# A change to a kernel

A Trainium2 kernel in Tile for eight cores. Each change is traced through the code before it is run; then its result is given, and at the end why.

## The inputs

From the reference program:

~~~python
D_MODEL = 1024
BATCH = 1
SEQ = 2048
DEPTH = 1
SSM_HEADS = 16
SSM_HEAD_DIM = 64
SSM_INNER = SSM_HEADS * SSM_HEAD_DIM
SSM_GROUPS = 4
SSM_HEADS_PER_GROUP = SSM_HEADS // SSM_GROUPS
SSM_STATE = 128
SSM_CONV = 4
SSM_CHUNK = 128
SSM_CONV_DIM = SSM_INNER + 2 * SSM_GROUPS * SSM_STATE
ATTN_HEAD_DIM = 64
ATTN_SLOTS = 8
ATTN_PATTERNS = ((128, 1), (512, 4), (2048, 16))
ATTN_GROUPS = len(ATTN_PATTERNS)
ATTN_Q_WIDTH = ATTN_GROUPS * ATTN_SLOTS * ATTN_HEAD_DIM
ATTN_KV_WIDTH = ATTN_SLOTS * ATTN_HEAD_DIM
ATTN_BLOCK = 128
SC_WIDTH = 512
SC_CONV = 3
N_BRANCH = 3
NORM_EPS = 1e-6
SPLITS = (
    SSM_INNER,
    SSM_CONV_DIM,
    SSM_HEADS,
    ATTN_Q_WIDTH,
    ATTN_KV_WIDTH,
    ATTN_KV_WIDTH,
    ATTN_KV_WIDTH,
    SC_WIDTH,
    SC_WIDTH,
    SC_WIDTH,
    SC_WIDTH,
    N_BRANCH * D_MODEL,
)
IN_WIDTH = sum(SPLITS)
SPLIT_OFFSETS = tuple(int(o) for o in np.cumsum(SPLITS)[:-1])
kernel_name = "hybrid_ssd_dilated_attn_shortconv"
def setup_float32(seed: int = 0) -> dict:
    key = jax.random.key(0)
    ks = jax.random.split(key, 16)
    def nrm(k, shape, scale):
        return jax.random.normal(k, shape, jnp.float32) * scale
    x = nrm(ks[0], (BATCH, SEQ, D_MODEL), 1.0)
    norm_pre = 1.0 + nrm(ks[1], (DEPTH, D_MODEL), 0.05)
    norm_post = 1.0 + nrm(ks[2], (DEPTH, D_MODEL), 0.05)
    w_in = nrm(ks[3], (DEPTH, D_MODEL, IN_WIDTH), D_MODEL ** -0.5)
    ssm_conv_w = nrm(ks[4], (DEPTH, SSM_CONV, SSM_CONV_DIM), SSM_CONV ** -0.5)
    ssm_conv_b = nrm(ks[5], (DEPTH, SSM_CONV_DIM), 0.01)
    dt0 = jnp.exp(jax.random.uniform(ks[6], (DEPTH, SSM_HEADS), jnp.float32,
                                     math.log(1e-3), math.log(1e-1)))
    dt_bias = dt0 + jnp.log(-jnp.expm1(-dt0))
    a_log = jnp.log(jax.random.uniform(ks[7], (DEPTH, SSM_HEADS), jnp.float32, 1.0, 16.0))
    d_skip = 1.0 + nrm(ks[8], (DEPTH, SSM_HEADS), 0.05)
    ssm_norm = 1.0 + nrm(ks[9], (DEPTH, SSM_INNER), 0.05)
    sc_conv_w = nrm(ks[10], (DEPTH, SC_CONV, SC_WIDTH), SC_CONV ** -0.5)
    p_ssm = nrm(ks[11], (DEPTH, SSM_INNER, D_MODEL), SSM_INNER ** -0.5)
    p_attn = nrm(ks[12], (DEPTH, ATTN_KV_WIDTH, D_MODEL), ATTN_KV_WIDTH ** -0.5)
    p_sc = nrm(ks[13], (DEPTH, SC_WIDTH, D_MODEL), SC_WIDTH ** -0.5)
    w_out = nrm(ks[14], (DEPTH, D_MODEL, D_MODEL), D_MODEL ** -0.5)
    return {"x": x, "norm_pre": norm_pre, "norm_post": norm_post, "w_in": w_in,
            "ssm_conv_w": ssm_conv_w, "ssm_conv_b": ssm_conv_b, "dt_bias": dt_bias,
            "a_log": a_log, "d_skip": d_skip, "ssm_norm": ssm_norm, "sc_conv_w": sc_conv_w,
            "p_ssm": p_ssm, "p_attn": p_attn, "p_sc": p_sc, "w_out": w_out}
def setup_float32(seed=0):
    import zlib
    import numpy as np
    out = dict(_drawn_inputs(seed))
    spreads = {}
    factors = {'ssm_conv_b': 6.037, 'd_skip': 9.164}
    for name, (base, spread) in spreads.items():
        noise = np.random.default_rng([zlib.crc32(name.encode()), seed]).standard_normal(out[name].shape)
        drawn = base * np.exp(spread * noise) if base else spread * noise
        out[name] = __import__('jax').numpy.asarray(drawn.astype(out[name].dtype))
    for name, factor in factors.items():
        out[name] = (out[name] * factor).astype(out[name].dtype)
    return out
def setup_inputs():
    return {k: jnp.asarray(v).astype(jnp.bfloat16) for k, v in setup_float32(0).items()}
~~~

## The kernel

This version passes the check below. Parts that the changes do not touch are left out, as marked.

~~~python
from concourse import mybir
import concourse.bass as bass
from concourse.libnrt import PhysicalAddress, get_dma_mask_from_physical, logical_to_physical_core_id
BF = mybir.dt.bfloat16
F = mybir.dt.float32
ACT = mybir.ActivationFunctionType
OP = mybir.AluOpType
AX = mybir.AxisListType
G = [list(range(8))]
NEG = -1.0e30
EPS = 1e-6
def input_shard_spec():
    return {}
def kernel(tc, ins, outs):
# ... lines 15 to 17 left out
    w_in = ins["w_in"]
    pid = nc.sync.partition_id()
    from contextlib import ExitStack
    es = ExitStack()
    with es:
        cp = es.enter_context(tc.sbuf_pool(name="const", bufs=1))
        big = es.enter_context(tc.sbuf_pool(name="big", bufs=1))
        wk = es.enter_context(tc.sbuf_pool(name="wk", bufs=1))
        ps = es.enter_context(tc.psum_pool(name="ps", bufs=1))
        def bank(tag, bufs, dt=F, cols=512):
            return ps.tile([128, cols], dt, name="ps_" + tag, tag=tag, bufs=bufs)
        bA = lambda dt=F, cols=512: bank("A", 3, dt, cols)
        bB = lambda dt=F, cols=512: bank("B", 3, dt, cols)
        bC = lambda dt=F, cols=512: bank("C", 2, dt, cols)
        def after(a, b, sync=False):
            cls = mybir.DependencyClass.Sync if sync else mybir.DependencyClass.NoSync
            tc.add_manual_dep(a.ins, b.ins.name, mybir.DependencyInfo(cls, mybir.DependencyReason.DATA), reason="order")
            return a
        prev_mm = [None]
        def chain(i):
            if prev_mm[0] is not None:
                after(i, prev_mm[0])
            prev_mm[0] = i
            return i
        def mm(*a, **k):
            return chain(nc.tensor.matmul(*a, **k))
# ... lines 44 to 55 stand in the diff
        wms = []
        def load_wm(i):
            t = big.tile([128, 8, 512], BF, name="wm", tag="wm", bufs=2)
            wms.append(t)
            return nc.sync.dma_start(out=t[:], in_=wi[:, :, 8208 + 512 * i:8208 + 512 * (i + 1)])
        bco = (pid % 2) * 512 + (pid // 2) * 128
        p128 = [0 + pid * 128, 1024 + pid * 128, 2048 + bco]
# ... lines 63 to 65 left out
        def load_w(t, gate=None):
            if t < 3:
                d = [nc.sync.dma_start(out=w1[:, :, t * 128:(t + 1) * 128], in_=wi[:, :, bass.ds(p128[t], 128)])]
            else:
                j = t - 3
                c0 = t * 128
                d = [nc.sync.dma_start(out=w1[:, :, c0:c0 + 64], in_=wi[:, :, bass.ds(lo[j] + pid * 64, 64)]),
                     nc.sync.dma_start(out=w1[:, :, c0 + 64:c0 + 128], in_=wi[:, :, bass.ds(hi[j] + pid * 64, 64)])]
            if gate is not None:
                for i in d:
# ... lines 76 to 82 stand in the diff
        nc.scalar.dma_start(out=hp[:, 0, :], in_=ins["dt_bias"][0:1, :].to_broadcast([128, 16]))
        nc.scalar.dma_start(out=hp[:, 1, :], in_=ins["a_log"][0:1, :].to_broadcast([128, 16]))
        prow = cp.tile([128, 128], BF, name="prow")
        nc.vector.memset(prow[:], 0.0)
        nc.scalar.dma_start(out=prow[8:16, :], in_=ins["ssm_norm"][0].rearrange("(k p) -> k p", p=128))
        cw = ins["ssm_conv_w"][0]
        cbias = ins["ssm_conv_b"]
        gbco = (apid % 2) * 512 + (apid // 2) * 128
        for i, o in enumerate((apid * 128, 1024 + gbco)):
            nc.scalar.dma_start(out=prow[16 + 5 * i:20 + 5 * i, :], in_=cw[:, bass.ds(o, 128)])
            nc.scalar.dma_start(out=prow[20 + 5 * i:21 + 5 * i, :], in_=cbias[:, bass.ds(o, 128)])
        nc.scalar.dma_start(out=prow[31:34, 64:128], in_=ins["sc_conv_w"][0][:, bass.ds(apid * 64, 64)])
        dsk2 = cp.tile([1, 2], BF, name="dsk2")
        nc.scalar.dma_start(out=dsk2[:], in_=ins["d_skip"][:, bass.ds(apid * 2, 2)])
        npost = cp.tile([128, 1024], BF, name="npost")
# ... lines 98 to 100 left out
        onesf = cp.tile([128, 128], F, name="onesf")
        tri = cp.tile([128, 128], F, name="tri")
        id2 = cp.tile([64, 32], BF, name="id2")
        mask1 = cp.tile([128, 256], BF, name="mask1")
        nc.vector.memset(onesf[:], 1.0)
        nc.vector.memset(onesb[:], 1.0)
        nc.gpsimd.affine_select(ident[:], onesb[:], pattern=[[1, 128]], compare_op=OP.is_equal, fill=0.0, base=0, channel_multiplier=-1)
        nc.gpsimd.affine_select(tri[:], onesf[:], pattern=[[1, 128]], compare_op=OP.is_ge, fill=0.0, base=0, channel_multiplier=-1)
        nc.vector.tensor_scalar(nident[:], ident[:], scalar1=-1.0, scalar2=None, op0=OP.mult)
        nc.vector.tensor_tensor(id2[:], in0=ident[0:64, 0:32], in1=ident[0:64, 32:64], op=OP.add)
        nc.vector.memset(mask1[:], 0.0)
        nc.gpsimd.affine_select(mask1[:, 0:128], mask1[:, 0:128], pattern=[[1, 128]], compare_op=OP.is_ge, fill=NEG, base=0, channel_multiplier=-1)
        nc.gpsimd.affine_select(mask1[:, 128:256], mask1[:, 128:256], pattern=[[-1, 128]], compare_op=OP.is_ge, fill=NEG, base=0, channel_multiplier=1)
        epsc = cp.tile([128, 3], F, name="epsc")
        nc.vector.memset(epsc[:, 0:1], EPS)
        nc.vector.memset(epsc[:, 1:2], 4 * EPS)
        nc.vector.memset(epsc[:, 2:3], 1.0)
        negh = cp.tile([128, 2], F, name="negh")
        nc.vector.memset(negh[:, 0:1], -0.5)
        nc.vector.memset(negh[:, 1:2], -1.0)
        npp = bB(BF, 1024)
# ... lines 122 to 142 stand in the diff
            tp = bA(BF, 1024)
            for k in range(8):
                tr(tp[:, k * 128:(k + 1) * 128], xn[:, k * 128:(k + 1) * 128], ident[:])
            tpv = tp[:].rearrange("p (k i t) -> p i k t", k=8, i=2)
            for i in range(2):
                hev.append(nc.vector.tensor_tensor(
                    hT[:, 2 * a + i], in0=tpv[:, i], in1=npc[:].unsqueeze(2).to_broadcast([128, 8, 64]), op=OP.mult))
        with tc.collective(replica_groups=G, shared_outs=[bigA[:, 4096 * u:4096 * (u + 1)] for u in range(4)], sems=4) as cc:
            for u in range(4):
                inc = cc.remote_dma_broadcast_einops(
                    bigA[:, 4096 * u:4096 * (u + 1)].rearrange("p (r f) -> p r f", r=8), hT[:, u].rearrange("p k t -> p (k t)"),
                    remote_sem=cc.sems[u], repeat="R p f -> S p R f")
            for u in range(4):
                cc.wait_inc(cc.sems[u], inc, acquire=[bigA[:, 4096 * u:4096 * (u + 1)]])
        pps = bB(BF, 1024)
        nc.vector.tensor_copy(prow[64:65, :].rearrange("o (h p) -> o h p", h=2), dsk2[0:1, :].unsqueeze(2).to_broadcast([1, 2, 64]))
# ... lines 159 to 178 left out
        with tc.collective(replica_groups=G, shared_outs=[plr[:]], sems=1) as cc:
            (rv,) = cc.sems
            inc = cc.remote_dma_broadcast_einops(plr[:], pl[:].rearrange("p s b a h -> p s (b a h)"), remote_sem=rv, rearrange="R p S f -> S p R f")
            trig_dt = cc.last_trigger
            cc.wait_inc(rv, inc, acquire=[plr[:]])
# ... lines 184 to 192 left out
        def merge_half(i, half, late=False):
            wm = wms[i]
            pt = bA()
            for q in range(2):
                c = half * 2 + q
                for k in range(8):
                    m = mm(pt[:, q * 256:(q + 1) * 256], wm[:, k, c * 128:(c + 1) * 128], hT[:, :, k, :], start=k == 0, stop=k == 7)
            dst = gt[:, i * 4 + half * 2:i * 4 + half * 2 + 2, :]
            pv = pt[:].rearrange("p (a b) -> p a b", a=2)
            if late:
                exps.append(after(nc.scalar.activation(dst, pv, ACT.Tanh, scale=0.5), exp_tab[0]))
            else:
                silu(dst, pv, ACT.Tanh, scale=0.5)
            return m
        m00 = merge_half(0, 0)
        m01 = merge_half(0, 1)
        for t in (XS, T4, T1, T2):
            load_w(t, m00)
        after(load_wm(1), m01, True)
# ... lines 212 to 217 stand in the diff
        def proj(t, u):
# ... lines 219 to 226 stand in the diff
        H = slice(64, 128)
        L = slice(0, 64)
        big4 = {}
        for nm in ("xs", "B", "C", "z"):
            big4[nm] = wk.tile([128, 2048], BF, name="f_" + nm, tag="f_" + nm)
# ... lines 232 to 241 stand in the diff
            for u in range(4):
                pt = proj(t, u)
                if ti == 0 and u == 0:
                    tr(pps[:, 0:128], prow[:], ident[:])
                    nc.vector.tensor_copy(pc[:], pps[:, 0:128])
                nc.scalar.copy(raw[:, 4 + 512 * u:4 + 512 * (u + 1)], pt[:])
                ca = wk.tile([128, 512], F, name="ca", tag="ca", bufs=2)
                nc.scalar.activation(ca[:], raw[:, 4 + 512 * u:4 + 512 * (u + 1)], ACT.Identity, scale=pc[:, pb + 3:pb + 4], bias=pc[:, pb + 4:pb + 5])
                for j in range(3):
                    nc.vector.scalar_tensor_tensor(ca[:], in0=raw[:, 1 + j + 512 * u:1 + j + 512 * (u + 1)], scalar=pc[:, pb + j:pb + j + 1], in1=ca[:], op0=OP.mult, op1=OP.add)
                silu(dst[:, S512(u)], ca[:])
            if ti == 0:
                with tc.collective(replica_groups=G, shared_outs=[bcd[:]], sems=1) as cc:
                    (rv,) = cc.sems
                    inc = cc.remote_dma_broadcast_einops(bcd[:], bcown[:], remote_sem=rv, repeat="R p f -> S R p f")
                    cc.wait_inc(rv, inc, acquire=[bcd[:]])
        grp = (pid // 2) * 2
        nc.sync.dma_start(out=BT[:], in_=bcd[bass.ds(grp, 1)].rearrange("o p f -> (o p) f"))
        nc.sync.dma_start(out=CT[:], in_=bcd[bass.ds(grp + 1, 1)].rearrange("o p f -> (o p) f"))
        qk = big.tile([128, 16384], BF, name="qk", tag="qk")
        qT = qk[:, 0:6144].rearrange("p (g t) -> p g t", g=3)
        kT = qk[:, 6144:8192]
        vT = qk[:, 8192:10240]
        vt = qk[:, 10240:16384].rearrange("p (b f) -> p b f", f=128)
# ... lines 266 to 272 stand in the diff
        after(nc.vector.memset(cu[H, 0:2], 0.0), hev[3])
        after(nc.vector.memset(kT[64:65, :], 1.0), hev[3])
        after(nc.gpsimd.memset(vt[:, :, 64:128], 1.0), trig_dt)
        def v8(ap):
            return ap.rearrange("p (s t) -> p s t", s=8)
        def t_unit(j, u):
            sl = S512(u)
            pt = proj(T1 + j, u)
            dst = (qT[L, 0, sl], qT[L, 1, sl], qT[L, 2, sl], kT[L, sl], vT[L, sl])[j]
# ... lines 282 to 284 left out
            if j == 3:
                nc.vector.tensor_copy(dst, pt[L, :])
            else:
                nc.scalar.copy(dst, pt[L, :])
            if j == 1:
                nc.vector.tensor_tensor(cu[H, 2 + 512 * u:2 + 512 * (u + 1)], in0=pt[H, :], in1=qT[H, 0, sl], op=OP.mult)
            elif j == 2:
                nc.vector.tensor_tensor(gss[H, sl], in0=pt[H, :], in1=gss[H, sl], op=OP.mult)
            elif j == 3:
                silu(gss[H, sl], pt[H, :])
            else:
                silu(gsa[H, sl], pt[H, :])
        dt32 = cp.tile([128, 16, 2], F, name="dt32")
        a32 = cp.tile([128, 16, 2], F, name="a32")
        ncs = cp.tile([128, 32], F, name="ncs")
        dec = cp.tile([128, 16, 2], F, name="dec")
        cdec = cp.tile([128, 32], F, name="cdec")
        cst = cp.tile([64, 128], BF, name="cst")
        plv = plr[:].rearrange("p (j s) (b a h) -> p s b a j h", s=2, b=2, a=2)
        for b, d in ((0, dt32), (1, a32)):
            dv = d[:].rearrange("p (a i j) h -> p a i j h", a=2, i=2)
# ... lines 306 to 315 stand in the diff
                c = 4 * q + i
                tr(tp[:, i * 128:(i + 1) * 128], xsT[:, c * 128:(c + 1) * 128], ident[:])
            nc.vector.tensor_tensor(
                xdt[:, 4 * q:4 * q + 4, :, :].rearrange("p c h d -> p (c h) d"), in0=tp[:, 0:512].rearrange("p (c d) -> p c d", d=64),
                in1=dt32[:, 4 * q:4 * q + 4, :].rearrange("p c h -> p (c h)").unsqueeze(2).to_broadcast([128, 8, 64]), op=OP.mult)
        def b_tr(q):
            tp = bB(BF, 1024)
# ... lines 323 to 325 left out
            nc.scalar.copy(Bt[:, 8 * q:8 * q + 8, :].rearrange("p c n -> p (c n)"), tp[:])
        v2v = vT.rearrange("p (n i r) -> p n r i", n=4, r=4)
        v3v = vT.rearrange("p (i r) -> p r i", r=16)
        def v_tr(g):
            tp = bB(BF, 1024)
            for b in range(16):
                src = (vT[L, b * 128:(b + 1) * 128], v2v[L, b // 4, b % 4, :], v3v[L, b, :])[g]
                tr(tp[:, b * 64:(b + 1) * 64], src, ident[0:64, 0:64])
            nc.scalar.copy(vt[:, g * 16:(g + 1) * 16, 0:64], tp[:].rearrange("p (b d) -> p b d", d=64))
        def short_conv(u):
            sl = S512(u)
            sa = wk.tile([128, 512], F, name="sa", tag="ca", bufs=2)
            nc.vector.tensor_scalar(sa[H, :], cu[H, 2 + 512 * u:2 + 512 * (u + 1)], scalar1=pc[H, 33:34], scalar2=None, op0=OP.mult)
            for j in range(2):
                nc.vector.scalar_tensor_tensor(sa[H, :], in0=cu[H, j + 512 * u:j + 512 * (u + 1)], scalar=pc[H, 31 + j:32 + j], in1=sa[H, :], op0=OP.mult, op1=OP.add)
            nc.gpsimd.tensor_tensor(tok(acsend, u, H), in0=v8(sa[H, :]), in1=v8(gss[H, sl]), op=OP.mult)
        q2v = qT[:, 1, :].rearrange("p (n i r) -> p n r i", n=4, r=4)
        k2v = kT.rearrange("p (m r) -> p r m", r=4)
        q2w = qT[:, 1, :].rearrange("p (m r) -> p r m", r=4)
# ... lines 345 to 356 stand in the diff
                steps.append((16 + n * 4 + r, q2v[L, n, r, :], k2v[L, r, max(0, n - 1) * 128:(n + 1) * 128], n == 0))
        for r in range(16):
            steps.append((32 + r, q3v[L, r, :], k3v[L, r, :], True))
        mstep_.append(mstep)
        def z_unit(u):
# ... lines 362 to 365 left out
        for half in range(2):
            m1l = merge_half(1, half)
        after(load_wm(3), m1l, True)
        for u in range(4):
# ... lines 370 to 380 stand in the diff
            xs_tr(u)
        csp = bB()
        a32f = a32[:].rearrange("p c h -> p (c h)")
        mm(csp[:, 0:32], tri[:], a32f, start=True, stop=True)
        mm(csp[:, 64:96], onesf[:], a32f, start=True, stop=True)
        mm(csp[0:32, 128:256], a32f, tri[:], start=True, stop=True)
        nc.vector.tensor_scalar(ncs[:], csp[:, 0:32], scalar1=-1.0, scalar2=None, op0=OP.mult)
        cstot = cp.tile([128, 32], F, name="cstot")
        nc.vector.tensor_copy(cstot[:], csp[:, 64:96])
        decf = dec[:].rearrange("p c h -> p (c h)")
        nc.vector.tensor_tensor(decf, in0=cstot[:], in1=ncs[:], op=OP.add)
        nc.vector.tensor_copy(cst[0:32, :], csp[0:32, 128:256])
# ... lines 393 to 402 stand in the diff
        wps = W2[:, 0:8192].rearrange("p (k d) -> p k d", k=8)
        wpac = W2[:, 8192:16384].rearrange("p (k d) -> p k d", k=8)
        wo = W2[:, 16384:24576].rearrange("p (k d) -> p k d", k=8)
        nc.sync.dma_start(out=wps[:], in_=ins["p_ssm"][0].rearrange("(k p) d -> p k d", p=128))
        mxb = cp.tile([128, 48], BF, name="mxb")
        R64 = slice(64, 65)
        nc.vector.tensor_scalar(mxb[:, 0:16], mx[:, 0:16], scalar1=-1.0, scalar2=None, op0=OP.mult)
        nc.vector.tensor_scalar(mxb[:, 16:32], mx[:, 16:32], scalar1=-1.0, scalar2=None, op0=OP.mult)
        nc.vector.tensor_scalar(mxb[:, 32:48], mx[:, 32:48], scalar1=-1.0, scalar2=None, op0=OP.mult)
        mtp = bB(BF, 1024)
# ... lines 413 to 424 left out
        for s in silus:
            after(lnexp, s)
        exp_tab.append(lnexp)
        def lx(i):
            exps.append(i)
            return after(i, lnexp)
        lx(nc.scalar.activation(decf, decf, ACT.Exp))
        lx(nc.scalar.activation(cdec[:], cstot[:], ACT.Exp))
        for q in range(4):
# ... lines 434 to 442 stand in the diff
                c = 4 * q + i
                mm(p[:, i * 128:(i + 1) * 128], BT[:, c * 128:(c + 1) * 128], CT[:, c * 128:(c + 1) * 128], start=True, stop=True)
            nc.scalar.copy(cb[:, 4 * q:4 * q + 4, :].rearrange("p c l -> p (c l)"), p[:])
        def u_group(q):
            up = bB()
            for i in range(4):
                c = 4 * q + i
                mm(up[:, i * 128:(i + 1) * 128], Bt[:, c, :], xdd[:, c, :, :].rearrange("p h d -> p (h d)"), start=True, stop=True)
            ub = wk.tile([128, 512], F, name="ub", tag="ub", bufs=3)
# ... lines 452 to 463 left out
        EC = {}
        yps = {}
        def ssm_a(pr):
# ... lines 467 to 471 left out
            E = wk.tile([128, 2, 2, 128], BF, name="E", tag="E", bufs=3)
            Cp = wk.tile([128, 2, 2, 128], BF, name="Cp", tag="Cp", bufs=3)
# ... lines 474 to 480 left out
            EC[pr] = (E, Cp)
        def ssm_b(pr):
            q = pr // 2
            if pr % 2 == 0:
                yps[q] = bC()
            yp = yps[q]
            E, Cp = EC[pr]
            for i in range(2):
                c = 2 * pr + i
                for h in range(2):
                    o = yp[64 * h:64 * h + 64, (c % 4) * 128:(c % 4 + 1) * 128]
                    mm(o, xdt[:, c, h, :], E[:, i, h, :], start=True, stop=c == 0)
                    if c > 0:
                        mm(o, Sb[:, c, h * 64:(h + 1) * 64], Cp[:, i, h, :], start=False, stop=True)
            if pr % 2 == 1:
                yt = wk.tile([128, 512], F, name="yt", tag="ca", bufs=2)
# ... lines 497 to 510 stand in the diff
            sx[0](nc.scalar.activation(dst, src, ACT.Exp, scale=0.125))
        def s3(q):
            sp = bB()
            for i in range(4):
                mm(sp[:, i * 128:(i + 1) * 128], k3v[K65, 4 * q + i, :], q3v[K65, 4 * q + i, :], start=True, stop=True)
            d = P3[:, 4 * q:4 * q + 4, :]
            pexp(d, sp[:].rearrange("p (a b) -> p a b", a=4))
            nc.gpsimd.affine_select(d, d, pattern=[[0, 4], [1, 128]], compare_op=OP.is_ge, fill=0.0, base=0, channel_multiplier=-1)
        def sblock(u, g):
            tiles = []
            for pr in range(2):
                sp = bB()
                Pt = Pall[g][:, u, pr]
                w = 256
                for i in range(2):
                    b = 2 * pr + i
# ... lines 527 to 552 left out
        def scores(u):
            pts[u] = (sblock(u, 0), sblock(u, 1))
# ... lines 555 to 580 left out
        def fill():
            if gates:
                i, half = gates.pop(0)
                m = merge_half(i, half, late=True)
                if half == 1 and i + 2 < 6:
                    after(load_wm(i + 2), m, True)
                if (i, half) == (3, 1):
                    after(nc.sync.dma_start(out=wpac[L], in_=ins["p_attn"][0].rearrange("(k p) d -> p k d", p=64)), m, True)
                    after(nc.sync.dma_start(out=wpac[H], in_=ins["p_sc"][0].rearrange("(k p) d -> p k d", p=64)), m, True)
        cb_group(0)
        cb_group(1)
        fill()
        cb_group(2)
        u_group(0)
        cb_group(3)
        u_group(1)
        fill()
        u_group(2)
# ... lines 599 to 628 stand in the diff
        def lx2(i):
            return after(i, lnexp2)
        sx[0] = lx2
        def gnorm(hf):
            ysq = wk.tile([128, 8, 128], BF, name="ysq", tag="mr", bufs=2)
            nc.vector.tensor_tensor(ysq[:], in0=yr[:, hf], in1=yr[:, hf], op=OP.mult)
            rsg = wk.tile([128, 4, 128], F, name="rsg", tag="ca", bufs=2)
            sp = bA()
            for g in range(4):
                for m in range(2):
                    mm(sp[:, g * 128:(g + 1) * 128], onesb[:], ysq[:, 2 * g + m, :], start=m == 0, stop=m == 1)
            rf = rsg[:].rearrange("p a b -> p (a b)")
            lx2(nc.scalar.activation(rf, sp[:], ACT.Ln, scale=1.0 / 256, bias=epsc[:, 0:1]))
            lx2(nc.scalar.activation(rf, rf, ACT.Exp, scale=-0.5))
            for k in range(8):
                nc.vector.scalar_tensor_tensor(yr[:, hf, k, :], in0=yr[:, hf, k, :], scalar=pc[:, 8 + k:9 + k], in1=rsg[:, k // 2, :], op0=OP.mult, op1=OP.mult)
        def tk(hf):
            return slice(128 * hf, 128 * hf + 128)
        def p_ssm(hf, dg):
            P0 = bA()
            for i in range(4):
                d = dg * 4 + i
                for k in range(8):
                    mm(P0[:, i * 128:(i + 1) * 128], wps[:, k, d * 128:d * 128 + 128], yr[:, hf, k, :], start=k == 0, stop=k == 7)
# ... lines 653 to 698 stand in the diff
                    phys = [logical_to_physical_core_id(arm.logical - rank + r, arm.node_id_4) for r in range(8)]
                    masks = [get_dma_mask_from_physical(p, phys[0]) for p in phys]
                    if rank:
                        dst = PhysicalAddress.from_phys(phys[0], node_id=arm.node_id_4)
                        cc.remote_dma(o[:, rank], fin, remote_sem=cc.sems[0], pid=dst.pnc, routing_id=dst.rid, dma_engine_mask=masks[rank])
# ... lines 704 to 733 stand in the diff
~~~

## The check

Each version is built for the chip and then run in the instruction-level simulator with its race detector on. The run must end, and the outputs must be finite and agree with the reference within bounds. A version can fail by a data race, a semaphore race, a deadlock, NaN or inf, wrong values, a read of memory that it has not written, or a refusal by the build. The simulator fills memory that was never written with NaN and refuses most reads of bytes that still belong to an earlier tile. Tile gives a tile its slot at its first write; tiles of one tag take their slots in the order in which the code first writes them, while other ready work may be reordered; a deadlock over slots is found when the kernel is built. The race detector takes semaphore waits and drains, with what follows from them, as order. Queue order serves between TensorE's matmuls and transposes, except in the row-tile case below; on another engine it does not order a compute instruction's write after an earlier compute instruction's read, whatever the distance. It also counts as data races, when nothing orders them, two engines on one PSUM bank and 32-partition quadrant, reads included; two matmuls from different row tiles of one tiling mode into one bank and quadrant; and two Pool instructions in which different Q7 cores both read or both write the same 16 partitions, the cores being counted from each operand's start partition. A wait on an engine's compute instruction covers its earlier compute instructions. Most reads of SBUF or PSUM bytes last written under another tensor's name are refused, padding included.

## Change 1, to the kernel above

~~~diff
--- before.py
+++ after.py
@@ -44,12 +44,14 @@
         def tr(*a):
             return chain(nc.tensor.transpose(*a))
         xt = cp.tile([128, 2, 1024], BF, name="xt")
+        wi = w_in[0].rearrange("(k p) c -> p k c", p=128)
+        wm0 = big.tile([128, 8, 512], BF, name="wm", tag="wm", bufs=2)
+        nc.scalar.dma_start(out=wm0[:, :, 0:256], in_=wi[:, :, 8208:8464])
         xv = x[0].rearrange("(q c) d -> q c d", c=512)
         for a in range(2):
             nc.sync.dma_start(out=xt[:, a, :], in_=xv[2 * a:2 * a + 2, bass.ds(pid * 64, 64), :])
         npr = cp.tile([8, 128], BF, name="npr")
         nc.scalar.dma_start(out=npr[:], in_=ins["norm_pre"][0].rearrange("(k p) -> k p", p=128))
-        wi = w_in[0].rearrange("(k p) c -> p k c", p=128)
         bigA = big.tile([128, 24576], BF, name="bigA", tag="bigA")
         w1 = bigA[:, 16384:24576].rearrange("p (k c) -> p k c", k=8)
         hall = bigA[:, 0:16384].rearrange("p (u r k t) -> p u r k t", u=4, r=8, k=8)
@@ -76,7 +78,8 @@
                     after(i, gate, True)
         wdt = cp.tile([128, 8, 16], BF, name="wdt")
         hp = cp.tile([128, 2, 16], BF, name="hp")
-        load_wm(0)
+        wms.append(wm0)
+        nc.sync.dma_start(out=wm0[:, :, 256:512], in_=wi[:, :, 8464:8720])
         nc.sync.dma_start(out=wdt[:], in_=wi[:, :, 3072:3088])
         load_w(TBC)
         apid = nc.scalar.partition_id()
@@ -122,21 +125,25 @@
         tr(npp[:, 0:8], npr[:], ident[0:8, 0:8])
         npc = cp.tile([128, 8], F, name="npc")
         nc.vector.tensor_copy(npc[:], npp[:, 0:8])
+        pairs = cp.tile([128, 128], F, name="pairs")
+        nc.gpsimd.affine_select(pairs[:], onesf[:], pattern=[[1, 128]], compare_op=OP.is_equal, fill=0.0, base=0, channel_multiplier=-1)
+        nc.vector.tensor_copy(pairs[0:64, 64:128], pairs[0:64, 0:64])
+        nc.vector.tensor_copy(pairs[64:128, 0:64], pairs[64:128, 64:128])
+        npost2 = cp.tile([128, 512], BF, name="npost2")
+        xu = cp.tile([128, 2, 512], BF, name="xu")
         maskm = cp.tile([128, 256], BF, name="maskm")
         for i, sg in enumerate((1, -1)):
             nc.gpsimd.affine_select(maskm[:, 128 * i:128 * i + 128], onesb[:], pattern=[[sg, 128]], compare_op=OP.is_ge, fill=0.0, base=0, channel_multiplier=-sg)
         nc.scalar.preload_act_table_set("natural_log_exp_and_others")
-        ss0 = cp.tile([128, 2], F, name="ss0")
+        ss0 = cp.tile([128, 4], F, name="ss0")
         rs0 = cp.tile([128, 2], F, name="rs0")
         hT = cp.tile([128, 4, 8, 64], BF, name="hT")
         hev = []
         for a in range(2):
             junk = wk.tile([128, 1024], BF, name="junk", tag="rd", bufs=2)
-            if a == 0:
-                nc.scalar.activation(junk[:], xt[:, a, :], ACT.Square, accum_out=ss0[:, a:a + 1])
-            else:
-                nc.vector.tensor_tensor_reduce(junk[:], in0=xt[:, a, :], in1=xt[:, a, :], scale=1.0, scalar=0.0, op0=OP.mult, op1=OP.add, accum_out=ss0[:, a:a + 1])
-            nc.scalar.activation(rs0[:, a:a + 1], ss0[:, a:a + 1], ACT.Ln, scale=1.0 / 1024, bias=epsc[:, 0:1])
+            nc.scalar.activation(junk[:, 0:512], xt[:, a, 0:512], ACT.Square, accum_out=ss0[:, a:a + 1])
+            nc.vector.tensor_tensor_reduce(junk[:, 512:1024], in0=xt[:, a, 512:1024], in1=xt[:, a, 512:1024], scale=1.0 / 1024, scalar=EPS, op0=OP.mult, op1=OP.add, accum_out=ss0[:, 2 + a:3 + a])
+            nc.scalar.activation(rs0[:, a:a + 1], ss0[:, a:a + 1], ACT.Ln, scale=1.0 / 1024, bias=ss0[:, 2 + a:3 + a])
             nc.scalar.activation(rs0[:, a:a + 1], rs0[:, a:a + 1], ACT.Exp, scale=-0.5)
             xn = wk.tile([128, 1024], BF, name="xn", tag="mr", bufs=2)
             nc.vector.tensor_scalar(xn[:], xt[:, a, :], scalar1=rs0[:, a:a + 1], scalar2=None, op0=OP.mult)
@@ -212,6 +219,10 @@
         for t in (T3, T5, Z):
             load_w(t, m01)
         after(nc.sync.dma_start(out=npost[:], in_=ins["norm_post"][0:1, :].to_broadcast([128, 1024])), m01, True)
+        for n in range(2):
+            rows = slice(64 * n, 64 * n + 64)
+            after(nc.sync.dma_start(out=npost2[rows], in_=ins["norm_post"][0:1, 512 * n:512 * n + 512].to_broadcast([64, 512])), m01, True)
+            after(nc.sync.dma_start(out=xu[rows], in_=xv[2:4, bass.ds(pid * 64, 64), 512 * n:512 * n + 512].rearrange("u t c -> t u c")), m01, True)
         after(load_wm(2), m01, True)
         todo = []
         mstep_ = []
@@ -219,8 +230,8 @@
             pt = bA()
             for k in range(8):
                 mm(pt[:], w1[:, k, t * 128:(t + 1) * 128], hall[:, u, :, k, :], start=k == 0, stop=k == 7)
-                if todo and k in (1, 4, 7):
-                    mstep_[0](*todo.pop(0))
+                if todo and k in (2, 6):
+                    mstep_[0](todo.pop(0), todo.pop(0))
             return pt
         def S512(u):
             return slice(512 * u, 512 * (u + 1))
@@ -232,10 +243,10 @@
         xsT, BT, CT, zT = (big4[n] for n in ("xs", "B", "C", "z"))
         raws = []
         for ti in range(2):
-            raw = wk.tile([128, 4 + 2048], BF, name="raw", tag="r", bufs=5)
+            raw = wk.tile([128, 4 + 2048], BF, name="raw", tag="r", bufs=4)
             after(nc.vector.memset(raw[:, 0:4], 0.0), hev[3])
             raws.append(raw)
-        bcown = wk.tile([128, 2048], BF, name="bcown", tag="r", bufs=5)
+        bcown = wk.tile([128, 2048], BF, name="bcown", tag="r", bufs=4)
         bcd = nc.dram_tensor("bcd", [8, 128, 2048], BF)
         pc = cp.tile([128, 128], F, name="pc")
         for ti, (t, raw, dst, pb) in enumerate(((TBC, raws[1], bcown, 21), (XS, raws[0], xsT, 16))):
@@ -266,7 +277,10 @@
         gsa = vT
         ysend = wk.tile([128, 2, 8, 128], BF, name="ysend")
         acsend = wk.tile([128, 2, 8, 128], BF, name="acsend")
+        acl = acsend[:, 1].rearrange("p s (u t) -> p (s u t)", u=2).rearrange("p (u s t) -> p u s t", u=2, s=8)
         def tok(buf, u, rows):
+            if buf is acsend and u > 1:
+                return acl[rows, u - 2]
             return buf[rows, u // 2, :, 64 * (u % 2):64 * (u % 2) + 64]
         cu = wk.tile([128, 2050], BF, name="cu", tag="cu")
         gss = wk.tile([128, 2048], BF, name="gss", tag="gss")
@@ -306,10 +320,9 @@
             for i in range(2):
                 for s in range(2):
                     nc.vector.tensor_copy(dv[64 * s:64 * s + 64, :, i], plv[64 * i:64 * i + 64, s, b])
-        xdt = wk.tile([128, 16, 2, 64], BF, name="xdt", tag="r", bufs=5)
-        xdd = wk.tile([128, 16, 2, 64], BF, name="xdd", tag="r", bufs=5)
-        Bt = wk.tile([128, 16, 128], BF, name="Bt", tag="r", bufs=5)
-        Sb = wk.tile([128, 16, 128], BF, name="Sb", tag="r", bufs=5)
+        xdt = wk.tile([128, 16, 2, 64], BF, name="xdt", tag="r", bufs=4)
+        xdd = wk.tile([128, 16, 2, 64], BF, name="xdd", tag="r", bufs=4)
+        Bt = wk.tile([128, 16, 128], BF, name="Bt", tag="r", bufs=4)
         def xs_tr(q):
             tp = bB(BF, 1024)
             for i in range(4):
@@ -345,12 +358,15 @@
         q3v = qT[:, 2, :].rearrange("p (i r) -> p r i", r=16)
         k3v = kT.rearrange("p (i r) -> p r i", r=16)
         mx = cp.tile([128, 48], F, name="mx")
-        def mstep(j, lhsT, rhs, first):
-            n = 128 if first else 256
+        def mstep(*pair):
             sp = bB()
-            mm(sp[:, 0:n], lhsT, rhs, start=True, stop=True)
-            jk = wk.tile([128, 256], BF, name="jk", tag="jk", bufs=2)
-            nc.vector.tensor_tensor_reduce(jk[:, 0:n], in0=sp[:, 0:n], in1=mask1[:, 256 - n:256], scale=1.0, scalar=NEG, op0=OP.add, op1=OP.max, accum_out=mx[:, j:j + 1])
+            for i, (j, lhsT, rhs, first) in enumerate(pair):
+                n = 128 if first else 256
+                mm(sp[:, 256 * i:256 * i + n], lhsT, rhs, start=True, stop=True)
+            for i, (j, lhsT, rhs, first) in enumerate(pair):
+                n = 128 if first else 256
+                jk = wk.tile([128, 256], BF, name="jk", tag="jk", bufs=2)
+                nc.vector.tensor_tensor_reduce(jk[:, 0:n], in0=sp[:, 256 * i:256 * i + n], in1=mask1[:, 256 - n:256], scale=1.0, scalar=NEG, op0=OP.add, op1=OP.max, accum_out=mx[:, j:j + 1])
         steps = [(n, qT[L, 0, n * 128:(n + 1) * 128], kT[L, max(0, n - 1) * 128:(n + 1) * 128], n == 0) for n in range(16)]
         for n in range(4):
             for r in range(4):
@@ -370,11 +386,11 @@
             t_unit(0, u)
         for u in range(4):
             t_unit(1, u)
-            todo += steps[4 * u:4 * u + 4]
+            todo += steps[4 * u:4 * u + 4] if u < 3 else []
+        todo += steps[12:16]
         todo += steps[16:32]
         for u in range(4):
             t_unit(2, u)
-            short_conv(u)
         todo += steps[32:48]
         for u in range(4):
             t_unit(4, u)
@@ -393,10 +409,10 @@
         nc.vector.tensor_tensor(cst[32:64, :], in0=csp[0:32, 128:256], in1=cst[0:32, :], op=OP.subtract)
         for u in range(4):
             z_unit(u)
+            short_conv(u)
             if u < 3:
                 v_tr(u)
-        while todo:
-            mstep(*todo.pop(0))
+        assert not todo
         b_tr(0)
         b_tr(1)
         W2 = big.tile([128, 24576], BF, name="W2", tag="bigA")
@@ -434,9 +450,11 @@
             nc.gpsimd.tensor_tensor(
                 xdd[:, 4 * q:4 * q + 4, :, :].rearrange("p c h d -> p (c h) d"), in0=xdt[:, 4 * q:4 * q + 4, :, :].rearrange("p c h d -> p (c h) d"),
                 in1=dec[:, 4 * q:4 * q + 4, :].rearrange("p c h -> p (c h)").unsqueeze(2).to_broadcast([128, 8, 64]), op=OP.mult)
+        Sbt = wk.tile([128, 2050], BF, name="Sb", tag="cu")
+        Sb = Sbt[:, 0:2048].rearrange("p (c n) -> p c n", c=16)
         S = cp.tile([128, 2, 64], F, name="S")
         Sf = S[:].rearrange("p h d -> p (h d)")
-        cb = wk.tile([128, 16, 128], BF, name="cb", tag="r", bufs=5)
+        cb = wk.tile([128, 16, 128], BF, name="cb", tag="r", bufs=4)
         def cb_group(q):
             p = bC()
             for i in range(4):
@@ -497,14 +515,14 @@
                 nc.vector.scalar_tensor_tensor(yt[:], in0=xsT[:, S512(q)], scalar=pc[:, 64:65], in1=yp[:], op0=OP.mult, op1=OP.add)
                 nc.vector.tensor_tensor(tok(ysend, q, slice(0, 128)), in0=v8(yt[:]), in1=v8(zT[:, S512(q)]), op=OP.mult)
         yr = wk.tile([128, 2, 8, 128], BF, name="yr", tag="yr")
-        def a2a(dst, src, hf):
-            with tc.collective(replica_groups=G, shared_outs=[dst[:, hf]], sems=1) as cc:
+        def a2a(dst, src):
+            with tc.collective(replica_groups=G, shared_outs=[dst], sems=1) as cc:
                 (rv,) = cc.sems
-                inc = cc.remote_dma_broadcast_einops(dst[:, hf], src[:, hf], remote_sem=rv, rearrange="R p S f -> S p R f")
-                cc.wait_inc(rv, inc, acquire=[dst[:, hf]])
+                inc = cc.remote_dma_broadcast_einops(dst, src, remote_sem=rv, rearrange="R p S f -> S p R f")
+                cc.wait_inc(rv, inc, acquire=[dst])
         Pall = [None, None]
         Pall_ = lambda: [big.tile([128, 4, 2, 2, 256], BF, name=f"Pall{g}", tag="wm", bufs=2) for g in range(2)]
-        P3 = wk.tile([128, 16, 128], BF, name="P3", tag="r", bufs=5)
+        P3 = wk.tile([128, 16, 128], BF, name="P3", tag="gss")
         K65 = slice(0, 65)
         sx = [lx]
         def pexp(dst, src):
@@ -599,30 +617,30 @@
         ssm_a(0)
         u_group(3)
         ssm_a(1)
-        fill()
         for pr in range(8):
             ssm_b(pr)
             if pr + 2 < 8:
                 ssm_a(pr + 2)
-            if pr < 5:
+            if pr < 6:
                 fill()
-            else:
-                if pr == 5:
-                    Pall[:] = Pall_()
-                    s3(0)
-                    s3(1)
-                elif pr == 6:
-                    s3(2)
-                    s3(3)
+            elif pr == 6:
+                Pall[:] = Pall_()
+                s3(0)
+                s3(1)
             if pr == 3:
-                a2a(yr, ysend, 0)
-        a2a(yr, ysend, 1)
-        after(nc.sync.dma_start(out=wo[:], in_=ins["w_out"][0].rearrange("(k p) d -> p k d", p=128)), prev_mm[0], True)
+                a2a(yr[:, 0], ysend[:, 0])
+        a2a(yr[:, 1], ysend[:, 1])
         gv = gt[:].rearrange("p (b d) t -> p b d t", b=3)
-        acr = wk.tile([128, 2, 8, 128], BF, name="acr", tag="f_B")
+        acb = wk.tile([128, 2048], BF, name="acb", tag="f_B")
+        acr = acb[:, 0:1024].rearrange("p (s t) -> p s t", s=8)
+        acr2 = acb[:, 1024:2048].rearrange("p (u s t) -> p u s t", u=2, s=8)
         m0all = wk.tile([128, 2, 2, 4, 128], BF, name="m0all", tag="f_C")
-        mTall = wk.tile([128, 2, 8, 128], BF, name="mTall", tag="f_xs")
-        finall = wk.tile([128, 2, 1024], BF, name="finall", tag="f_z")
+        mTb = wk.tile([128, 2048], BF, name="mTb", tag="f_xs")
+        mTall = mTb[:, 0:1024].rearrange("p (d t) -> p d t", d=8)
+        mTu = mTb[:, 1024:2048].rearrange("p (u d t) -> p u d t", u=2, d=8)
+        finb = wk.tile([128, 2048], BF, name="finb", tag="f_z")
+        finall = finb[:, 0:1024]
+        finu = finb[:, 1024:2048].rearrange("p (u c) -> p u c", u=2)
         lnexp2 = nc.scalar.preload_act_table_set("natural_log_exp_and_others")
         for e in exps:
             after(lnexp2, e)
@@ -653,46 +671,35 @@
             m = m0all[:, hf, dg]
             nc.vector.scalar_tensor_tensor(m, in0=gv[:, 0, dg * 4:dg * 4 + 4, tk(hf)], scalar=1.0, in1=P0[:].rearrange("p (a b) -> p a b", a=4), op0=OP.add, op1=OP.mult)
         def p_ac(hf, dg):
-            Pa, Pb = (bB(), bB()) if hf and dg else (bA(), bA())
+            Pa, Pb = bA(), bA()
             for i in range(4):
                 d = dg * 4 + i
                 dc = slice(d * 128, d * 128 + 128)
                 oc = slice(i * 128, i * 128 + 128)
                 for k in range(8):
-                    mm(Pa[:, oc], wpac[L, k, dc], acr[L, hf, k, :], start=k == 0, stop=k == 7)
-                    mm(Pb[:, oc], wpac[H, k, dc], acr[H, hf, k, :], start=k == 0, stop=k == 7)
+                    mm(Pa[:, oc], wpac[L, k, dc], acr[L, k, :], start=k == 0, stop=k == 7)
+                    mm(Pb[:, oc], wpac[H, k, dc], acr[H, k, :], start=k == 0, stop=k == 7)
             ds = slice(dg * 4, dg * 4 + 4)
             m = m0all[:, hf, dg]
             for b, P in ((1, Pa), (2, Pb)):
                 t = wk.tile([128, 4, 128], BF, name="m1", tag="E", bufs=3)
                 nc.vector.scalar_tensor_tensor(t[:], in0=gv[:, b, ds, tk(hf)], scalar=1.0, in1=P[:].rearrange("p (a b) -> p a b", a=4), op0=OP.add, op1=OP.mult)
-                nc.vector.tensor_tensor(mTall[:, hf, ds, :] if b == 2 else m, in0=m, in1=t[:], op=OP.add)
-        ot = [W2[:, 8192 * h:8192 * (h + 1)].rearrange("p (r d) -> p r d", r=8) for h in range(2)]
-        def w_out(hf):
-            mT = mTall[:, hf]
-            ops = [bC(), bC()]
-            for dg in range(2):
-                for n in range(2):
-                    for d in range(4 * dg, 4 * dg + 4):
-                        mm(ops[n][:], mT[:, d, :], wo[:, d, n * 512:(n + 1) * 512], start=d == 0, stop=d == 7)
-            fs = wk.tile([128, 4], F, name="fs", tag="fs", bufs=2)
-            for n in range(2):
-                jk2 = wk.tile([128, 512], BF, name="jk2", tag="E", bufs=3)
-                nc.scalar.activation(jk2[:], ops[n][:], ACT.Square, accum_out=fs[:, n:n + 1])
-            nc.vector.tensor_tensor(fs[:, 2:3], in0=fs[:, 0:1], in1=fs[:, 1:2], op=OP.add)
-            nc.vector.tensor_scalar(fs[:, 2:3], fs[:, 2:3], scalar1=1.0 / 1024, scalar2=4 * EPS, op0=OP.mult, op1=OP.add)
-            nc.gpsimd.tensor_tensor(fs[:, 3:4], in0=fs[:, 2:3], in1=negh[:, 0:1], op=OP.pow)
-            fin = finall[:, hf]
-            for n in range(2):
-                cs_ = slice(n * 512, (n + 1) * 512)
-                fo = wk.tile([128, 512], BF, name="fo", tag="Cp", bufs=3)
-                if n == 0:
-                    nc.vector.scalar_tensor_tensor(fo[:], in0=ops[n][:], scalar=fs[:, 3:4], in1=npost[:, cs_], op0=OP.mult, op1=OP.mult)
-                else:
-                    nc.scalar.activation(fo[:], ops[n][:], ACT.Identity, scale=fs[:, 3:4])
-                    nc.vector.tensor_tensor(fo[:], in0=fo[:], in1=npost[:, cs_], op=OP.mult)
-                nc.vector.tensor_tensor(fin[:, cs_], in0=fo[:], in1=xt[:, hf, cs_], op=OP.add)
-            o = ot[hf]
+                nc.vector.tensor_tensor(mTall[:, ds, :] if b == 2 else m, in0=m, in1=t[:], op=OP.add)
+        def p_acu(u):
+            Pa, Pb = (bB(), bB()) if u == 3 else (bA(), bA())
+            for d in range(8):
+                dc = slice(d * 128, d * 128 + 128)
+                oc = slice(d * 64, d * 64 + 64)
+                for k in range(8):
+                    mm(Pa[:, oc], wpac[L, k, dc], acr2[L, u - 2, k, :], start=k == 0, stop=k == 7)
+                    mm(Pb[:, oc], wpac[H, k, dc], acr2[H, u - 2, k, :], start=k == 0, stop=k == 7)
+            tu = slice(64 * u, 64 * u + 64)
+            m = m0all[:, 1].rearrange("p g d t -> p (g d) t")[:, :, 64 * (u - 2):64 * (u - 2) + 64]
+            for b, P in ((1, Pa), (2, Pb)):
+                t = wk.tile([128, 8, 64], BF, name="m1", tag="E", bufs=3)
+                nc.vector.scalar_tensor_tensor(t[:], in0=gv[:, b, :, tu], scalar=1.0, in1=P[:].rearrange("p (a b) -> p a b", a=8), op0=OP.add, op1=OP.mult)
+                nc.vector.tensor_tensor(mTu[:, u - 2] if b == 2 else m, in0=m, in1=t[:], op=OP.add)
+        def gather0(o, fin):
             with tc.collective(replica_groups=G, shared_outs=[o], sems=1, alternate_barrier_sems=True) as cc:
                 for arm in tc.SwitchCoreId([mybir.EngineType.Pool], n=256):
                     rank = arm.logical % 8
@@ -704,30 +711,78 @@
                     else:
                         cc.wait_entry_barrier(synchronizes=[o])
                         cc.wait_inc(cc.sems[0], sum(bin(m).count("1") for m in masks[1:]), acquire=[o])
+        def w_out0():
+            ops = [bC(), bC()]
+            for dg in range(2):
+                for n in range(2):
+                    for d in range(4 * dg, 4 * dg + 4):
+                        mm(ops[n][:], mTall[:, d, :], wo[:, d, n * 512:(n + 1) * 512], start=d == 0, stop=d == 7)
+            fs = wk.tile([128, 4], F, name="fs", tag="fs", bufs=3)
+            for n in range(2):
+                jk2 = wk.tile([128, 512], BF, name="jk2", tag="E", bufs=3)
+                nc.scalar.activation(jk2[:], ops[n][:], ACT.Square, accum_out=fs[:, n:n + 1])
+            nc.vector.tensor_tensor(fs[:, 2:3], in0=fs[:, 0:1], in1=fs[:, 1:2], op=OP.add)
+            nc.vector.tensor_scalar(fs[:, 2:3], fs[:, 2:3], scalar1=1.0 / 1024, scalar2=4 * EPS, op0=OP.mult, op1=OP.add)
+            nc.gpsimd.tensor_tensor(fs[:, 3:4], in0=fs[:, 2:3], in1=negh[:, 0:1], op=OP.pow)
+            for n in range(2):
+                cs_ = slice(n * 512, (n + 1) * 512)
+                fo = wk.tile([128, 512], BF, name="fo", tag="Cp", bufs=3)
+                nc.scalar.activation(fo[:], ops[n][:], ACT.Identity, scale=fs[:, 3:4])
+                nc.vector.tensor_tensor(fo[:], in0=fo[:], in1=npost[:, cs_], op=OP.mult)
+                nc.vector.tensor_tensor(finall[:, cs_], in0=fo[:], in1=xt[:, 0, cs_], op=OP.add)
+            gather0(ot0, finall)
             for i in range(2):
-                q = 2 * hf + i
                 rows = slice(64 * i, 64 * i + 64)
-                nc.sync.dma_start(out=out[0, 512 * q:512 * q + 64, :], in_=fin[rows])
-                nc.sync.dma_start(out=out[0, 512 * q + 64:512 * (q + 1), :].rearrange("(r t) d -> t r d", r=7), in_=o[rows, 1:8])
+                nc.sync.dma_start(out=out[0, 512 * i:512 * i + 64, :], in_=finall[rows])
+                nc.sync.dma_start(out=out[0, 512 * i + 64:512 * (i + 1), :].rearrange("(r t) d -> t r d", r=7), in_=ot0[rows, 1:8])
+        def w_outu(u):
+            o = bC()
+            for d in range(8):
+                for n in range(2):
+                    mm(o[64 * n:64 * n + 64, :], mTu[:, u - 2, d, :], wo[:, d, n * 512:(n + 1) * 512], start=d == 0, stop=d == 7)
+            fs = wk.tile([128, 4], F, name="fs", tag="fs", bufs=3)
+            jk2 = wk.tile([128, 512], BF, name="jk2", tag="E", bufs=3)
+            nc.scalar.activation(jk2[:], o[:], ACT.Square, accum_out=fs[:, 0:1])
+            sp = bA()
+            mm(sp[:, 0:1], pairs[:], fs[:, 0:1], start=True, stop=True)
+            nc.vector.tensor_scalar(fs[:, 2:3], sp[:, 0:1], scalar1=1.0 / 1024, scalar2=4 * EPS, op0=OP.mult, op1=OP.add)
+            nc.gpsimd.tensor_tensor(fs[:, 3:4], in0=fs[:, 2:3], in1=negh[:, 0:1], op=OP.pow)
+            fo = wk.tile([128, 512], BF, name="fo", tag="Cp", bufs=3)
+            fin = finu[:, u - 2]
+            nc.vector.scalar_tensor_tensor(fo[:], in0=o[:], scalar=fs[:, 3:4], in1=npost2[:], op0=OP.mult, op1=OP.mult)
+            nc.vector.tensor_tensor(fin, in0=fo[:], in1=xu[:, u - 2], op=OP.add)
+            gather0(otu[:, u - 2], fin)
+            for n in range(2):
+                rows = slice(64 * n, 64 * n + 64)
+                cs_ = slice(512 * n, 512 * n + 512)
+                nc.sync.dma_start(out=out[0, 512 * u:512 * u + 64, cs_], in_=fin[rows])
+                nc.sync.dma_start(out=out[0, 512 * u + 64:512 * (u + 1), cs_].rearrange("(r t) d -> t r d", r=7), in_=otu[rows, u - 2, 1:8])
         scores(0)
+        s3(2)
+        s3(3)
         gnorm(0)
         scores(1)
+        p_ssm(0, 0)
         gnorm(1)
-        p_ssm(0, 0)
         p_ssm(0, 1)
+        after(nc.sync.dma_start(out=wo[:], in_=ins["w_out"][0].rearrange("(k p) d -> p k d", p=128)), prev_mm[0], True)
         pv(0)
+        scores(2)
         p_ssm(1, 0)
-        scores(2)
         pv(1)
-        a2a(acr, acsend, 0)
+        a2a(acr, acsend[:, 0])
+        scores(3)
         p_ssm(1, 1)
-        scores(3)
         pv(2)
+        a2a(acr2[:, 0], acl[:, 0])
         p_ac(0, 0)
         pv(3)
-        a2a(acr, acsend, 1)
+        a2a(acr2[:, 1], acl[:, 1])
+        ot0 = W2[:, 0:8192].rearrange("p (r d) -> p r d", r=8)
+        otu = big.tile([128, 2, 8, 512], BF, name="otu", tag="qk")
         p_ac(0, 1)
-        w_out(0)
-        p_ac(1, 0)
-        p_ac(1, 1)
-        w_out(1)
+        w_out0()
+        p_acu(2)
+        w_outu(2)
+        p_acu(3)
+        w_outu(3)
~~~

### Trace

1. The hunks in order.
 - (a) `wi` moves up. `wm0` (tag `wm`) is filled in two halves, one per queue.
 - (b) `wms.append(wm0)` replaces `load_wm(0)`.
 - (c) New constants `pairs`, `npost2`, `xu`. `ss0` becomes 4 wide, and the sum of squares is split over two engines.
 - (d) `npost2` and `xu` are loaded.
 - (e) `proj` pops two pairs, at k = 2 and 6, and `mstep` takes a pair in one bank.
 - (f) Tag `r` goes from 5 to 4 slots; `Sb` moves to tag `cu` and `P3` to tag `gss`.
 - (g) `acl` and `tok` change the layout of `acsend` for u = 2, 3.
 - (h) `short_conv` moves to the z loop, and the drain loop becomes `assert not todo`.
 - (i) `a2a` takes whole slices.
 - (j) `fill` and `s3` are rescheduled.
 - (k) Tiles `acb`, `mTb`, `finb` are split into views.
 - (l) `p_ac` is cut to half 0, and `p_acu`, `w_out0`, `w_outu`, `gather0` are new.
 - (m) `ot0` is a view of `W2`; `otu` is a new tile on tag `qk`.
 - (n) The final order is rewritten and the `wo` load moves.

2. Hunks (a) and (b). Columns 8208:8464 and 8464:8720 are each 256 wide and join to 8208:8720, the old `load_wm(0)` range. `wms[0]` is `wm0`, and `load_wm(1)` still appends second. Both halves are written before `merge_half(0, ...)` reads them. This closes.

3. Hunk (c). The scalar engine gives S0, the sum over 512 columns. The vector engine gives EPS + S1/1024, if `scalar` seeds the reduction as `scalar=NEG` does under max in `mstep`. Ln then sees S0/1024 + S1/1024 + EPS, the old argument. `pairs` starts as an identity from `onesf`, and the two copies stay within their own partitions, giving `pairs[k, m] = 1` when k equals m mod 64. Its diagonal blocks are written before both copies.

4. Hunk (d). `xv[2:4, ...]` is [2, 64, 512], rearranged to [64, 2, 512], and `xu[rows]` is [64, 2, 512]. Rows 64n hold columns 512n, which matches `o[64 * n:64 * n + 64, :]` later.

5. Hunks (e) and (h): is `todo` always even and finally empty? Each `proj` with work pops 4.
 - `t_unit(1, 0)` runs empty, then 4 are added. At u = 1 and u = 2, 4 are popped and 4 added. At u = 3, 4 are popped and none added, leaving 0.
 - Then 4 + 16 = 20 are added. Four `t_unit(2, u)` pop 16, leaving 4.
 - 16 more make 20. Four `t_unit(4, u)` pop 16, leaving 4.
 - The first z projection pops the last 4, if `z_unit` calls `proj`; its body is left out.
 Steps 16:32 read `qT` group 1 after all four `t_unit(1, u)`, and steps 32:48 read group 2 after `t_unit(2, u)`. In a bank the pair uses columns 0:n and 256:256+n, 512 fp32 at most. The second `start=True` clears bits only, per the Trainium skill's PSUM page, and the first product is already complete.

6. Hunk (f), tag `r`. First writes run raw0, raw1, bcown, xdt, Bt, xdd, cb over four slots. Bt needs a raw back, xdd and cb need two more. raw0 ends with the XS convolution and raw1 with the TBC convolution, and bcown ends with its broadcast. Live together later are xdt, Bt, xdd and cb, exactly four, with no fifth user. No cycle appears.
 `Sb` on `cu`: the last `cu` reader is `short_conv(3)` in the z loop, written before the first `Sb` write, and the tile size is 2050 both times. `Sb` is read only for `c > 0`; its writers are in left-out lines. `P3` on `gss`: `gss` is last read in `short_conv(3)`, and the four `s3` calls fill all 16 blocks of `P3`.

7. Hunk (g). `acsend[:, 1]` has 1024 elements, seen as u = 2, s = 8, t = 64. `acl[rows, u - 2]` is [64, 8, 64], the shape of `v8` of a 512-column slice. Sender and receiver agree: `acr2[:, 0]` is [128, 8, 64] and so is `acl[:, 0]`.

8. Hunk (j). The old code called `fill` twice early, once before the loop, then five times: 8. The new code calls it twice, then for pr = 0..5: 8. So `Pall_()` at pr = 6 still follows the last `merge_half`. `s3(2)` and `s3(3)` come after `sx[0] = lx2`, so their exponentials are ordered after the second table preload.

9. Hunks (k) and (l), arithmetic and banks. `p_acu` writes 8 × 64 = 512 columns. L and H row tiles go to separate banks Pa and Pb, so the row-tile collision rule is respected. `w_outu` writes two column tiles, partitions 0:64 and 64:128 of one bank. The PSUM page makes zero regions per bank and quadrant, so the interleaved groups do not clear each other. `mm(sp[:, 0:1], pairs[:], fs[:, 0:1])` is fp32 on both sides and adds the two halves' sums. The pool reads only SBUF in the `pow`.

10. Hunk (m), `ot0`. It is `W2[:, 0:8192]`, the bytes of `wps`. The last `p_ssm(1, 1)` comes before `w_out0()`. On every core those bytes were last written under `W2` by the `p_ssm` load, so even a core that receives nothing reads its own tensor's bytes.

11. Hunk (m), `otu`. It is `big.tile([128, 2, 8, 512], BF, name="otu", tag="qk")`, 8192 elements laid over the 16384-element `qk`. Who writes it? The only writer in print is `cc.remote_dma(o[:, rank], fin, ..., pid=dst.pnc, ...)` inside `gather0`. That sits under `if rank:` and its destination is `phys[0]`. So ranks 1 to 7 each write slot `rank` of rank 0's `otu`. On rank 0, slots 1:8 are filled and awaited by `cc.wait_inc`, with slot 0 unread.

12. Who reads it? In `w_outu`, outside the `SwitchCoreId` arms: `nc.sync.dma_start(out=..., in_=otu[rows, u - 2, 1:8])`. Nothing makes this depend on the rank, so all eight cores issue it. On ranks 1 to 7 no DMA lands in the local `otu`. For u = 2 the bytes are elements 512:4096 of the slot, which are `qT` in `qk[:, 0:6144]`. On rows 0:64 they were last written under the name `qk` by `t_unit`.

13. Could another line write `otu` on those ranks? No memset or load names it. `shared_outs=[o]` and `acquire=[o]` order accesses, but no printed line makes them move bytes on a sender. In the old code both gather buffers were views of `W2`, whose weights filled the same slots on each core; that cover holds for `ot0` and is lost for `otu`. The read is therefore of bytes belonging to an earlier tile, which the check refuses.

14. Remaining places. The `wo` load moves later but still precedes `w_out0`. Three gathers now use `alternate_barrier_sems=True` where there were two, so the third may return to the first one's semaphore; how these are reset is not in print. Space: `r` gives back 4104 bytes per partition, while `pairs`, `npost2` and `xu` take 512 + 1024 + 2048 = 3584, so nothing grows beyond small padding.

15. Weighing. The read of `otu` on ranks 1 to 7 happens on every schedule, at the output DMA of `w_outu(2)`. The barrier-semaphore reuse is only possible and would bite at the third gather, later. The forecast is a refused read of bytes still owned by `qk`.

Verdict before the run: it reads memory that it has not written, or goes out of bounds (chance of passing: 14 in 100).

### Result

The version read memory that it had not written, or went out of bounds.

~~~text
concourse.bass_interp.WorkerFailure: Worker process crashed during simulation: 3 (exit code 1), 7 (exit code 1), 8 (exit code 1)
Worker 3 raised RuntimeError: Attempt to read data for sbuf tensor otu_2118 (id: 188) accessed memory that's potentially conflicting with
- qk_486 (line 272, id: 60)
(The other workers' errors are in this exception's `raised`, and on stderr.)
~~~

## Why change 1 failed

Another version passed the same check. Against the failing version:

~~~diff
--- before.py
+++ after.py
@@ -731,10 +731,11 @@
                 nc.vector.tensor_tensor(fo[:], in0=fo[:], in1=npost[:, cs_], op=OP.mult)
                 nc.vector.tensor_tensor(finall[:, cs_], in0=fo[:], in1=xt[:, 0, cs_], op=OP.add)
             gather0(ot0, finall)
-            for i in range(2):
-                rows = slice(64 * i, 64 * i + 64)
-                nc.sync.dma_start(out=out[0, 512 * i:512 * i + 64, :], in_=finall[rows])
-                nc.sync.dma_start(out=out[0, 512 * i + 64:512 * (i + 1), :].rearrange("(r t) d -> t r d", r=7), in_=ot0[rows, 1:8])
+            with tc.If(pid == 0):
+                for i in range(2):
+                    rows = slice(64 * i, 64 * i + 64)
+                    nc.sync.dma_start(out=out[0, 512 * i:512 * i + 64, :], in_=finall[rows])
+                    nc.sync.dma_start(out=out[0, 512 * i + 64:512 * (i + 1), :].rearrange("(r t) d -> t r d", r=7), in_=ot0[rows, 1:8])
         def w_outu(u):
             o = bC()
             for d in range(8):
@@ -752,11 +753,12 @@
             nc.vector.scalar_tensor_tensor(fo[:], in0=o[:], scalar=fs[:, 3:4], in1=npost2[:], op0=OP.mult, op1=OP.mult)
             nc.vector.tensor_tensor(fin, in0=fo[:], in1=xu[:, u - 2], op=OP.add)
             gather0(otu[:, u - 2], fin)
-            for n in range(2):
-                rows = slice(64 * n, 64 * n + 64)
-                cs_ = slice(512 * n, 512 * n + 512)
-                nc.sync.dma_start(out=out[0, 512 * u:512 * u + 64, cs_], in_=fin[rows])
-                nc.sync.dma_start(out=out[0, 512 * u + 64:512 * (u + 1), cs_].rearrange("(r t) d -> t r d", r=7), in_=otu[rows, u - 2, 1:8])
+            with tc.If(pid == 0):
+                for n in range(2):
+                    rows = slice(64 * n, 64 * n + 64)
+                    cs_ = slice(512 * n, 512 * n + 512)
+                    nc.sync.dma_start(out=out[0, 512 * u:512 * u + 64, cs_], in_=fin[rows])
+                    nc.sync.dma_start(out=out[0, 512 * u + 64:512 * (u + 1), cs_].rearrange("(r t) d -> t r d", r=7), in_=otu[rows, u - 2, 1:8])
         scores(0)
         s3(2)
         s3(3)
~~~

The new tile `otu` (`tag="qk"`) takes over the slot of `qk`. Its only printed writer is `cc.remote_dma(o[:, rank], fin, ...)` under `if rank:`, aimed at `phys[0]`, so only rank 0 receives anything. Yet `w_outu` issues `in_=otu[rows, u - 2, 1:8]` on every core. On the other cores those bytes were last written under `qk`, and the simulator refuses the read. The message names `otu_2118` against `qk_486` on worker 3. The deciding rule, from the check's statement, is that most reads of SBUF or PSUM bytes last written under another tensor's name are refused.

The old gather buffers were views of `W2`. Their bytes had been written under that name by weight loads on each core, which let the same rankless read through; `ot0` keeps that cover.

Both hunks put the output DMAs under `tc.If(pid == 0)`. The second removes the refused read. The first guards the `ot0` read, which the message does not name. The read itself is gone on cores that never receive data, so this is a cure.

On a chip the read would fetch stale `qk` values and store them to `out` on the non-root cores. Rank 0's gathered result would be untouched.

The trace in hindsight. The forecast was right. Step 12 decided it: nothing ties the `otu` read to the rank, while step 11 had shown that only rank 0 is written. Recounted: `otu` slot u = 2, entries 1:8, is elements 512:4096, inside `qk[:, 0:6144]`; the `r` tag frees 4104 bytes against 3584 added. Step 5's final zero rested on the left-out body of `z_unit`; that the build reached simulation settles `assert not todo`. Step 3 assumed how `scalar` seeds the reduction, and step 6 left the writers of `Sb` to unseen lines. Step 14's doubt about `alternate_barrier_sems=True` over three gathers is settled for the simulator: the passing version keeps all three gathers and passes.

To carry over. When a gather's receive buffer moves from a view of an already written tile to a fresh tile, check that every core which reads it also receives data, or that the read is limited to the receiving core.
